# A change to a kernel

A Trainium2 kernel in Tile. Each change is traced through the code before it is run; then its result is given, and at the end why.

## The inputs

From the reference program:

~~~python
D_MODEL = 1024
BATCH = 1
SEQ = 128
DEPTH = 2
DEC_BATCH = 1
DEC_SEQ = 512
PAST_LEN = 128
GRID_W = 64
BRANCH_W = 512
N_BRANCH = 3
H_RET = 4
RET_DK = 64
RET_DV = 128
RET_CHUNK = 128
H_DIFF = 4
DIFF_HD = 64
H_MLA = 8
MLA_NOPE = 64
MLA_ROPE = 32
MLA_V = 64
Q_LORA = 384
KV_LORA = 256
MLA_SCALE = (MLA_NOPE + MLA_ROPE) ** -0.5
D_FF = -(-8 * D_MODEL // (3 * 256)) * 256
Q_BLOCK = 128
ROPE_BASE = 10000.0
EPS = 1e-6
IN_SIZES = (H_RET * RET_DK, H_RET * RET_DK, H_RET * RET_DV, H_RET * RET_DV,
            H_DIFF * 2 * DIFF_HD, H_DIFF * 2 * DIFF_HD, H_DIFF * 2 * DIFF_HD,
            Q_LORA, KV_LORA, MLA_ROPE, N_BRANCH * D_MODEL)
N_IN = sum(IN_SIZES)
kernel_name = 'hybrid_ret_diff_mla_dit_step'
~~~

The reference program's inputs, by name, type and shape:

~~~text
x_prompt: float32 [1, 128, 1024]
x_sample: float32 [1, 512, 1024]
state_ret_fwd: float32 [1, 2, 4, 64, 128]
state_ret_bwd: float32 [1, 2, 4, 64, 128]
cache_diff_k: float32 [1, 2, 128, 4, 128]
cache_diff_v: float32 [1, 2, 128, 4, 128]
cache_mla_ckv: float32 [1, 2, 128, 256]
cache_mla_kpe: float32 [1, 2, 128, 32]
c: float32 [1, 1024]
c_ctx: float32 [1024]
norm1_g: float32 [2, 1024]
norm2_g: float32 [2, 1024]
w_ada: float32 [2, 1024, 6144]
b_ada: float32 [2, 6144]
w_in: float32 [2, 1024, 6816]
ret_decay_fwd: float32 [2, 4]
ret_decay_bwd: float32 [2, 4]
diff_lambda: float32 [2, 4, 64]
mla_q_norm: float32 [2, 384]
mla_kv_norm: float32 [2, 256]
w_uq: float32 [2, 384, 768]
w_ukv: float32 [2, 256, 1024]
w_branch: float32 [2, 3, 512, 1024]
w_out: float32 [2, 1024, 1024]
w_ffn_in: float32 [2, 1024, 5632]
w_ffn_out: float32 [2, 2816, 1024]
final_g: float32 [1024]
~~~

## The kernel

This version passes the check below. Parts that the changes do not touch are left out, as marked.

~~~python
import math
from contextlib import ExitStack
import numpy as np
import concourse.bacc as bacc
import concourse.bass as bass
import concourse.tile as tile
from concourse import mybir
from concourse.bass_utils import run_bass_kernel_spmd
F32 = mybir.dt.float32
F32R = mybir.dt.float32r
I32 = mybir.dt.int32
AF = mybir.ActivationFunctionType
ALU = mybir.AluOpType
AX = mybir.AxisListType
PSUM = bass.MemoryType.PSUM
DRAM = bass.MemoryType.DRAM
P = 128
D = 1024
KT = 8
DEPTH = 2
T = 640
TK = 768
NB = 5
HALF = ((0, 256), (256, 384))
D_FF = 2816
FT = 22
EPS = 1e-6
MLA_SCALE = 96.0 ** -0.5
GRID_W = 64
FFN_PARTS = ((0, 8), (8, 16), (16, 22))
C_ID, C_ONE, C_DF, C_DB, C_SEL, C_VEC = 0, 128, 256, 384, 512, 514
C_C64, C_S64, C_C32, C_S32, C_END = 520, 776, 1032, 1160, 1288
V_ADA, V_N1, V_N2, V_FG, V_QN, V_KVN, V_END = 0, 96, 112, 128, 136, 142, 146
R_DEC, R_LAM, R_KVN, R_END = 0, 16, 528, 1040
class Kern:
    def __init__(self, ctx, nc, tc, io):
        self.nc, self.tc, self.io, self.ctx = nc, tc, io, ctx
        self.pe, self.act, self.dve, self.pool = nc.tensor, nc.scalar, nc.vector, nc.gpsimd
        self.gi, self.filling, self.fillers, self.pend = 0, False, [], None
        self.const = self.sb("const", 1)
        self.hp = self.sb("hp", 1)
        self.w = self.sb("w", 4)
        self.sm = self.sb("sm", 3)
        self.ps = ctx.enter_context(tc.tile_pool(name="ps", bufs=1, space=PSUM))
        self.dr = ctx.enter_context(tc.tile_pool(name="dr", bufs=1, space=DRAM))
    def sb(self, name, bufs, ctx=None, side=None):
        kw = {} if side is None else {"side": side}
        return (ctx or self.ctx).enter_context(
            self.tc.tile_pool(name=name, bufs=bufs, reuse_waits="tile", **kw))
    def S(self):
        return self.ps.tile([P, 2, 512], F32, tag="S", name="S", bufs=2)
    def Tp(self):
        return self.ps.tile([P, 512], F32, tag="T", name="Tp", bufs=2)
    def G(self):
        self.gi ^= 1
        tag = "G" if self.gi or self.filling else "O"
        return self.ps.tile([P, 512], F32, tag=tag, name="G", bufs=1)
    def O(self):
        return self.ps.tile([P, 512], F32, tag="O", name="O", bufs=1)
    def later(self, stage):
        if self.pend is not None:
            self.pend()
        self.pend = stage
    def plan(self, points, *gens):
        order = sorted(((i + 0.5) / n, j) for j, (_, n) in enumerate(gens) for i in range(n))
        self.fillers = [gens[j][0] for _, j in order]
        self.points, self.point, self.done, self.total = points, 0, 0, len(order)
    def fill(self):
        self.point += 1
        self.filling = True
        while self.done < min(self.total, -(-self.total * self.point // self.points)):
            next(self.fillers[self.done])
            self.done += 1
        self.filling = False
    def flush(self):
        while self.done < self.total:
            next(self.fillers[self.done])
            self.done += 1
    def split_hi(self, hi, src, eng=None):
        (eng or self.act).copy(hi, src)
    def split_lo(self, lo, src, hi, eng=None):
        (eng or self.dve).tensor_tensor(lo, src, hi.bitcast(F32), op=ALU.subtract)
    def load_w(self, src, cols):
        raw = self.w.tile([P, cols], F32, tag="raw", name="raw", bufs=3)
        self.nc.sync.dma_start(out=raw, in_=src)
        hi = self.w.tile([P, cols], F32R, tag="whi", name="whi")
        lo = self.w.tile([P, cols], F32R, tag="wlo", name="wlo")
        self.split_hi(hi, raw)
        self.split_lo(lo, raw, hi)
        return hi, lo
    def mm3(self, out, steps):
        n = len(steps)
        for i, (lh, ll, rh, rl) in enumerate(steps):
            self.pe.matmul(out, lh, rh, start=i == 0, stop=False)
            self.pe.matmul(out, lh, rl, start=False, stop=False)
            self.pe.matmul(out, ll, rh, start=False, stop=i == n - 1)
    def rsqrt(self, out, ssq, n, mul, mul2=1.0):
        v = self.sm.tile([P, n], F32, tag="rs_v", name="rs_v")
        a = self.sm.tile([P, n], F32, tag="rs_a", name="rs_a")
        y = self.sm.tile([P, n], F32, tag="rs_y", name="rs_y")
        self.dve.tensor_scalar(v, ssq, mul, EPS, op0=ALU.mult, op1=ALU.add)
        self.dve.tensor_scalar(y.bitcast(I32), v.bitcast(I32), 1, None, op0=ALU.arith_shift_right)
        self.dve.tensor_scalar(y.bitcast(I32), y.bitcast(I32), -1, 0x5F3759DF, op0=ALU.mult, op1=ALU.add)
        for it in range(4):
            self.dve.tensor_tensor(a, y, y, op=ALU.mult)
            self.dve.scalar_tensor_tensor(a, a, -0.5, v, op0=ALU.mult, op1=ALU.mult)
            self.dve.scalar_tensor_tensor(out if it == 3 else y, a, 1.5, y, op0=ALU.add, op1=ALU.mult)
        if mul2 != 1.0:
            self.dve.tensor_scalar(out, out, mul2, None, op0=ALU.mult)
    def load_small(self, pool, shape, src, name, bufs=None, eng=None):
        t = pool.tile(shape, F32, tag=name, name=name, bufs=bufs)
        (eng or self.pool).dma_start(out=t, in_=src)
        return t
    def setup(self):
        nc, io = self.nc, self.io
        self.cond = self.load_small(self.const, [P, KT, 2], io["cond"], "cond")
        self.ct = self.load_small(self.const, [P, C_END], io["consts"], "ct", eng=nc.scalar)
        self.pv = self.load_small(self.const, [P, V_END], io["pvec"], "pv", eng=nc.scalar)
        self.rows_dec = self.load_small(self.const, [P, 16], io["rows"][:, R_DEC:R_DEC + 16], "rdec")
        ct = self.ct
        self.ident = ct[:, C_ID:C_ID + 128]
        self.ones = ct[:, C_ONE:C_ONE + 128]
        self.eps = self.const.tile([P, 1], F32, name="epsc")
        self.dve.memset(self.eps, EPS)
        self.cs = self.const.tile([P, KT, 32], F32, name="cs")
        self.dve.memset(self.cs, 0.0)
        th = self.sm.tile([P, KT, 2], F32, tag="th", name="th")
        self.act.activation(th, self.cond, AF.Tanh, scale=0.5)
        self.dve.scalar_tensor_tensor(th, th, 1.0, self.cond, op0=ALU.add, op1=ALU.mult)
        self.dve.tensor_scalar(self.cs[:, :, 0:2], th, 0.5, None, op0=ALU.mult)
        x = self.rows_dec
        lg = self.const.tile([P, 16], F32, name="lg")
        e = self.sm.tile([P, 16], F32, tag="ls_e", name="ls_e")
        s = self.sm.tile([P, 16], F32, tag="ls_s", name="ls_s")
        s2 = self.sm.tile([P, 16], F32, tag="ls_s2", name="ls_s2")
        q = self.sm.tile([P, 16], F32, tag="ls_q", name="ls_q")
        d = self.dve
        self.act.activation(e, x, AF.Abs)
        self.act.activation(e, e, AF.Exp, scale=-1.0)
        d.tensor_scalar(s, e, 2.0, None, op0=ALU.add)
        d.reciprocal(s, s)
        d.tensor_tensor(s, s, e, op=ALU.mult)
        d.tensor_tensor(s2, s, s, op=ALU.mult)
        d.tensor_scalar(q, s2, 1.0 / 19.0, 1.0 / 17.0, op0=ALU.mult, op1=ALU.add)
        for k in (15, 13, 11, 9, 7, 5, 3, 1):
            d.tensor_tensor(q, q, s2, op=ALU.mult)
            d.tensor_scalar(q, q, 1.0 / k, None, op0=ALU.add)
        d.tensor_tensor(q, q, s, op=ALU.mult)
        d.tensor_scalar(e, x, 0.0, None, op0=ALU.min)
        d.scalar_tensor_tensor(lg, q, -2.0, e, op0=ALU.mult, op1=ALU.add)
        self.lg = lg
    def ada(self, l, chunks):
        if not hasattr(self, "mod"):
            self.mod = {}
        if l not in self.mod:
            self.mod[l] = self.const.tile([P, 48, 2], F32, name=f"mod{l}")
        mod = self.mod[l]
        for j in chunks:
            ps = self.G()
            for i in range(4):
                raw = self.w.tile([P, 2, 512], F32, tag="raw", name="rawa", bufs=3)
                self.nc.sync.dma_start(out=raw, in_=self.io["w_ada"][l, j, i])
                for kk in range(2):
                    k = 2 * i + kk
                    g = k % 4
                    self.pe.matmul(ps[32 * g:32 * g + 32, :], self.cs[:, k, :], raw[:, kk, :],
                                   start=k < 4, stop=k >= 4, tile_position=(0, 32 * g))
            r = self.w.tile([P, 512], F32, tag="raw", name="ada_r", bufs=3)
            self.act.copy(r, ps)
            ps2 = self.G()
            for c in range(4):
                self.pe.matmul(ps2[:, 2 * c:2 * c + 2], r[:, 128 * c:128 * c + 128],
                               self.ct[:, C_SEL:C_SEL + 2], start=True, stop=True)
            b = self.pv[:, V_ADA + 48 * l + 4 * j:V_ADA + 48 * l + 4 * j + 4]
            self.dve.tensor_tensor(mod[:, 4 * j:4 * j + 4, :], ps2[:, 0:8].rearrange("p (a b) -> p a b", b=2),
                                   b.unsqueeze(2).to_broadcast([P, 4, 2]), op=ALU.add)
            yield 1
    def mod_scale(self, l, which):
        a = self.const.tile([P, KT, 2], F32, tag=f"A{which}", name=f"A{which}_{l}", bufs=2)
        sc = self.mod[l][:, 24 * which + 8:24 * which + 16, :]
        g = self.pv[:, (V_N1 if which == 0 else V_N2) + 8 * l:][:, 0:8]
        self.dve.scalar_tensor_tensor(a, sc, 1.0, g.unsqueeze(2).to_broadcast([P, KT, 2]), op0=ALU.add, op1=ALU.mult)
        return a
    def groups(self, h):
        return ((0, 0, 128), (1, 128, 256)) if h == 0 else ((1, 0, 384),)
    def norm_rstd(self, h, x, pool):
        n = HALF[h][1]
        ss = pool.tile([P, 384], F32, tag="nss", name="nss", bufs=2)
        for k in range(KT):
            if k == 0:
                self.act.activation(ss[:, :n], x[:, k, :], AF.Square)
            else:
                sq = pool.tile([P, 384], F32, tag="nsq", name="nsq", bufs=2)
                self.act.activation(sq[:, :n], x[:, k, :], AF.Square)
                self.dve.tensor_tensor(ss[:, :n], ss[:, :n], sq[:, :n], op=ALU.add)
        ps = self.O()
        self.pe.matmul(ps[:, :n], self.ones, ss[:, :n], start=True, stop=True)
        r = pool.tile([P, 384], F32, tag="nr", name="nr", bufs=2)
        self.act.preload_act_table_set("natural_log_exp_and_others")
        self.act.activation(r[:, :n], ps[:, :n], AF.Ln, scale=1.0 / D, bias=self.eps)
        self.act.activation(r[:, :n], r[:, :n], AF.Exp, scale=-0.5)
        return r
    def norm(self, l, which, h, x, a, pool):
        n = HALF[h][1]
        r = self.norm_rstd(h, x, pool)
        hi = self.hp.tile([P, KT, n], F32R, tag=f"h{h}hi", name=f"h{h}hi")
        lo = self.hp.tile([P, KT, n], F32R, tag=f"h{h}lo", name=f"h{h}lo")
        sh = self.mod[l][:, 24 * which:24 * which + 8, :]
        for k in range(KT):
            t = pool.tile([P, 384], F32, tag="nt", name="nt", bufs=2)
            u = pool.tile([P, 384], F32, tag="nu", name="nu", bufs=2)
            self.dve.tensor_tensor(t[:, :n], x[:, k, :], r[:, :n], op=ALU.mult)
            for g, c0, c1 in self.groups(h):
                self.act.activation(u[:, c0:c1], t[:, c0:c1], AF.Identity, scale=a[:, k, g:g + 1], bias=sh[:, k, g:g + 1])
            self.split_hi(hi[:, k, :], u[:, :n])
            self.split_lo(lo[:, k, :], u[:, :n], hi[:, k, :])
        return hi, lo
    def load_x(self, pool, src):
        x = []
        for h in (0, 1):
            t = pool.tile([P, KT, HALF[h][1]], F32, tag=f"x{h}", name=f"x{h}", bufs=1)
            self.pool.dma_start(out=t, in_=src[h])
            x.append(t)
        return x
    def tok(self, act, k, b):
        h, o = (0, 128 * b) if b < 2 else (1, 128 * b - 256)
        hi, lo = act[h]
        return hi[:, k, o:o + 128], lo[:, k, o:o + 128]
    def a_gemm(self, ps, act, b, units):
        steps = []
        for hi, lo, k0, nk in units:
            for kk in range(nk):
                sh, sl = self.tok(act, k0 + kk, b)
                steps.append((sh, sl, hi[:, kk, :], lo[:, kk, :]))
        self.mm3(ps, steps)
    def load_a(self, src, npieces, nk, n):
        units = []
        for i in range(npieces):
            hi, lo = self.load_w(src[i], nk * n)
            units.append((hi.rearrange("p (k n) -> p k n", k=nk), lo.rearrange("p (k n) -> p k n", k=nk), i * nk, nk))
        return units
    def rope(self, pool, out, x, b, nb, nh, hd, tag="avs"):
        cc, ss = (C_C64, C_S64) if hd == 64 else (C_C32, C_S32)
        hh = hd // 2
        c = self.ct[:, cc + hd * b:cc + hd * (b + nb)].rearrange("p (a d) -> p a d", a=nb).unsqueeze(2).to_broadcast([P, nb, nh, hd])
        s = self.ct[:, ss + hd * b:ss + hd * (b + nb)].rearrange("p (a d) -> p a d", a=nb).unsqueeze(2)
        n = nb * nh * hd
        t, u = (pool.tile([P, n], F32, tag=tag, name="rp", bufs=2).rearrange("p (a h d) -> p a h d", a=nb, h=nh) for _ in range(2))
        d = self.dve
        d.tensor_tensor(t, x, c, op=ALU.mult)
        d.tensor_tensor(u[:, :, :, 0:hh], x[:, :, :, hh:hd], s[:, :, :, 0:hh].to_broadcast([P, nb, nh, hh]), op=ALU.mult)
        d.tensor_tensor(u[:, :, :, hh:hd], x[:, :, :, 0:hh], s[:, :, :, hh:hd].to_broadcast([P, nb, nh, hh]), op=ALU.mult)
        d.tensor_tensor(out, t, u, op=ALU.add)
    def softmax(self, sv, p, z, scale):
        mx = self.sm.tile([P, 1], F32, tag="mx", name="mx", bufs=4)
        self.dve.tensor_reduce(mx, sv, axis=AX.XY if len(sv.shape) == 3 else AX.X, op=ALU.max)
        self.dve.tensor_scalar(mx, mx, -scale, None, op0=ALU.mult)
        self.act.activation(p, sv, AF.Exp, bias=mx, scale=scale, accum_out=z)
        self.dve.reciprocal(z, z)
    def mla(self, l, act, yraw, pool):
        nc, io = self.nc, self.io
        d, a = self.dve, self.act
        ckpe = self.load_small(pool, [P, 32], io["ckpe"][l], "ckpe")
        ss = pool.tile([P, 3, NB], F32, name="mss")
        rs = pool.tile([P, 2, NB], F32, name="mrs")
        at_ = pool.tile([P, 2, NB, 336], F32, tag="vhl", name="mat")
        at = [at_[:, g] for g in range(2)]
        junk = pool.tile([P, 336], F32, tag="pth", name="mjunk", bufs=2)
        cq = (pool.tile([P, 3, T], F32R, name="cqh"), pool.tile([P, 3, T], F32R, name="cql"))
        ck = (pool.tile([P, 2, TK], F32R, name="ckh"), pool.tile([P, 2, TK], F32R, name="ckl"))
        NK = 3
        kts = [pool.tile([P, 2, TK], F32R, name=f"kt{i}") for i in range(NK)]
        for g in range(2):
            units = self.load_a(io["w_mla"][l, g], 4, 2, 336)
            for b in range(NB):
                ps = self.G()
                self.a_gemm(ps[:, :336], act, b, units)
                a.copy(at[g][:, b, :], ps[:, :336])
                for i, c0, c1 in (((0, 0, 256), (1, 288, 336)) if g == 0 else ((2, 0, 336),)):
                    a.activation(junk[:, 0:c1 - c0], at[g][:, b, c0:c1], AF.Square, accum_out=ss[:, i, b:b + 1])
            if g == 0:
                self.rsqrt(rs[:, 0, :], ss[:, 0, :], NB, 1.0 / 256)
                kp = pool.tile([P, 6, 32], F32, name="kp")
                a.copy(kp[:, 0, :], at[0][:, 0, 256:288])
                a.copy(kp[:, 1, :], ckpe)
                self.rope(pool, kp[:, 2:6, :].unsqueeze(2), at[0][:, 1:5, 256:288].unsqueeze(2), 0, 4, 1, 32)
                nc.gpsimd.dma_start(out=io["nkpe"][l], in_=kp[:, 0, :])
                for j in range(2):
                    t = self.Tp()
                    for i in range(3):
                        self.pe.transpose(t[0:32, 128 * i:128 * i + 128], kp[:, 3 * j + i, :], self.ident)
                    cs = slice(384 * j, 384 * j + 384)
                    k0 = kts[0]
                    self.split_hi(k0[64:96, 0, cs], t[0:32, 0:384])
                    self.split_lo(k0[64:96, 1, cs], t[0:32, 0:384], k0[64:96, 0, cs])
                    for k1 in kts[1:]:
                        d.tensor_copy(k1[64:96, :, cs], k0[64:96, :, cs].bitcast(F32))
                cckv = self.load_small(pool, [P, 256], io["cckv"][l], "avs", bufs=2)
                kvrow = self.load_small(pool, [P, 256], io["rows"][:, R_KVN + 256 * l:R_KVN + 256 * (l + 1)], "avs", bufs=2)
                for b in range(-1, NB):
                    if b < 0:
                        src = cckv
                    else:
                        src = pool.tile([P, 256], F32, tag="ptl", name="ckvn", bufs=2)
                        d.tensor_scalar(src, at[0][:, b, 0:256], rs[:, 0, b:b + 1], None, op0=ALU.mult)
                    if b == 0:
                        o = pool.tile([P, 256], F32, tag="pth", name="ckvo", bufs=2)
                        d.tensor_tensor(o, src, kvrow, op=ALU.mult)
                        nc.gpsimd.dma_start(out=io["nckv"][l], in_=o)
                    t = self.Tp()
                    c0 = 128 if b < 0 else (0 if b == 0 else 128 * (b + 1))
                    for k in range(2):
                        self.pe.transpose(t[:, 128 * k:128 * k + 128], src[:, 128 * k:128 * k + 128], self.ident)
# ... lines 314 to 322 left out
            else:
                d.tensor_tensor(ss[:, 1, :], ss[:, 1, :], ss[:, 2, :], op=ALU.add)
                self.rsqrt(rs[:, 1, :], ss[:, 1, :], NB, 1.0 / 384)
                for b in range(NB):
                    src = pool.tile([P, 384], F32, tag="ptl", name="cqn", bufs=2)
# ... lines 328 to 337 left out
        qp = pool.tile([P, NB, 256], F32, name="qp")
# ... lines 339 to 349 left out
        QH = ((0, 384), (384, 256))
        def v_proj(j):
            v = pool.tile([P, 6, 4, 2, 64], F32R, tag="vhl", name="vhl")
            wh, wl = self.load_w(io["w_v"][l, j], 512)
            for b in range(6):
                ps = self.G()
                self.mm3(ps[:, :256], [(ck[0][:, k, 128 * b:128 * b + 128], ck[1][:, k, 128 * b:128 * b + 128],
                                        wh[:, 256 * k:256 * k + 256], wl[:, 256 * k:256 * k + 256]) for k in range(2)])
                s = ps[:, :256].rearrange("p (h r) -> p h r", r=64)
                self.split_hi(v[:, b, :, 0, :], s)
                self.split_lo(v[:, b, :, 1, :], s, v[:, b, :, 0, :])
            return v
        def k_proj(pr):
            wh, wl = wu[pr] = self.load_w(io["w_qk"][l, pr], 640)
            ps = self.S()
            for j in range(2):
                self.mm3(ps[:, j, :384], [(wh[:, 384 + 128 * k:512 + 128 * k], wl[:, 384 + 128 * k:512 + 128 * k],
                                           ck[0][:, k, 384 * j:384 * j + 384], ck[1][:, k, 384 * j:384 * j + 384]) for k in range(2)])
            for e in range(2):
                kt = kts[(2 * pr + e) % NK]
                hv = kt[0:64, 0, :].rearrange("p (a n) -> p a n", a=2)
                self.split_hi(hv, ps[64 * e:64 * e + 64, :, :384])
                self.split_lo(kt[0:64, 1, :].rearrange("p (a n) -> p a n", a=2), ps[64 * e:64 * e + 64, :, :384], hv)
        def q_proj(pr, j):
# ... lines 374 to 381 left out
            for e in range(2):
                qt = qts[pr, e, j] = pool.tile([P, 2, n], F32R, tag="qt", name="qt", bufs=4)
# ... lines 384 to 406 left out
    def mla_scores(self, o, qt, q0, kt, k0, n):
        q = [qt[0:96, i, q0:q0 + 128] for i in range(2)]
        k = [kt[0:96, i, k0:k0 + n] for i in range(2)]
        self.mm3(o, [(q[0], q[1], k[0], k[1])])
    def mla_av(self, pool, v, hh, blks, pt, n, y):
        o = self.O()
        m = len(blks)
        for i, kb in enumerate(blks):
            hi, lo = pt(i)
            vv = v[:, kb, hh, :, :].rearrange("p a r -> p (a r)")
            self.pe.matmul(o[:, :n], vv, hi, start=i == 0, stop=False)
            self.pe.matmul(o[:, :n], vv, lo, start=False, stop=i == m - 1)
        s1 = pool.tile([64, 256], F32, tag="avs", name="avs", bufs=2)
        self.act.copy(s1[:, :n], o[64:128, :n])
        self.dve.tensor_tensor(y, o[0:64, :n], s1[:, :n], op=ALU.add)
    def mla_head(self, pool, qt, q0, kt, v, hh, y):
        ps = []
        for i in range(2):
            S = self.S()
            for j in range(2):
                self.mla_scores(S[:, j, 0:320], qt, q0 + 128 * i, kt, 128 + 320 * j, 320)
            p = pool.tile([P, T], F32, tag="p", name="p", bufs=4)
            z = self.sm.tile([P, 1], F32, tag="z", name="z", bufs=4)
# ... lines 430 to 433 left out
        def second():
            pts = []
            for k0, nk in ((0, 2), (2, 2), (4, 1)):
# ... lines 437 to 441 left out
                ph = pool.tile([P, 512], F32R, tag="pth", name="pth", bufs=2)
                pl = pool.tile([P, 512], F32R, tag="ptl", name="ptl", bufs=2)
# ... lines 444 to 450 left out
    def mla_prompt(self, pool, qt, kt, v, hh, y):
        S = self.S()
        ps = []
        for e in range(2):
            self.mla_scores(S[:, e, 0:128], qt[e], 0, kt[e], 0, 128)
            p = pool.tile([P, T], F32, tag="p", name="pp", bufs=4)
            z = self.sm.tile([P, 1], F32, tag="z", name="z", bufs=4)
# ... lines 458 to 460 left out
        def second():
            t = self.Tp()
            for e in range(2):
                self.pe.transpose(t[:, 128 * e:128 * e + 128], ps[e][:, :128], self.ident)
            ph = pool.tile([P, 512], F32R, tag="pth", name="pth", bufs=2)
            pl = pool.tile([P, 512], F32R, tag="ptl", name="ptl", bufs=2)
            self.split_hi(ph[:, :256], t[:, :256])
            self.split_lo(pl[:, :256], t[:, :256], ph[:, :256])
            for e in range(2):
                cs = slice(128 * e, 128 * e + 128)
                self.mla_av(pool, v, hh + e, (0,), lambda i: (ph[:, cs], pl[:, cs]), 128, y[64 * e:64 * e + 64, 0:128])
        self.later(second)
    def diff(self, l, act, yhi, ylo, ctx):
        nc, io = self.nc, self.io
# ... lines 475 to 478 left out
        pr_ = pool.tile([P, 2, 64], F32, tag="ra", name="lpr", bufs=2)
        d.tensor_tensor(pr_, lr[:, 0:4:2, :], lr[:, 1:4:2, :], op=ALU.mult)
        ls = pool.tile([P, 2], F32, name="lsum")
        d.tensor_reduce(ls, pr_, axis=AX.X, op=ALU.add)
        a.activation(ls, ls, AF.Exp)
        nlam = pool.tile([P, 1], F32, name="nlam")
# ... lines 485 to 488 left out
        def build(hd):
            hp, h = divmod(hd, 2)
            hs = slice(128 * h, 128 * h + 128)
            V[hd] = pool.tile([P, 6, 128], F32, tag="V", name="V", bufs=2)
            nc.gpsimd.dma_start(out=V[hd][:, 1, :], in_=io["cdv"][l, :, 128 * hd:128 * hd + 128])
            dv = self.dproj[hp, 2][:, :, hs]
            nc.gpsimd.dma_start(out=V[hd][:, 0, :], in_=dv[:, 0, :])
            nc.gpsimd.dma_start(out=V[hd][:, 2:6, :], in_=dv[:, 1:5, :])
            nc.gpsimd.dma_start(out=io["ndv"][l, :, 128 * hd:128 * hd + 128], in_=V[hd][:, 0, :])
            k1 = K1[hd] = pool.tile([P, 2, TK], F32R, tag="K1", name="K1", bufs=2)
            k2 = K2[hd] = pool.tile([P, TK], F32R, tag="K2", name="K2", bufs=2)
            r = pool.tile([P, 6, 128], F32, tag="ra", name="rk", bufs=2)
            nc.gpsimd.dma_start(out=r[:, 0, :], in_=self.dproj[hp, 1][:, 0, hs])
            nc.gpsimd.dma_start(out=r[:, 1, :], in_=io["cdk"][l, :, 128 * hd:128 * hd + 128])
            nc.gpsimd.dma_start(out=r[:, 2:6, :], in_=self.dproj[hp, 1][:, 1:5, hs])
            nc.gpsimd.dma_start(out=io["ndk"][l, :, 128 * hd:128 * hd + 128], in_=r[:, 0, :])
            rv = r.rearrange("p a (c d) -> p a c d", c=2)
            self.rope(pool, rv[:, 2:6], rv[:, 2:6], 0, 4, 2, 64, tag="rp")
            for j in range(3):
                x = rv[:, 2 * j:2 * j + 2]
                kh = pool.tile([P, 2, 2, 2, 64], F32R, tag="kh", name="kh", bufs=2)
                kl = pool.tile([P, 2, 2, 64], F32R, tag="kl", name="kl", bufs=2)
                for i in range(2):
                    a.copy(kh[:, i], x[:, i].unsqueeze(2).to_broadcast([P, 2, 2, 64]))
                self.split_lo(kl, x, kh[:, :, :, 0, :])
                t, t2 = self.Tp(), self.Tp()
                for i in range(2):
                    for c in range(2):
                        self.pe.transpose(t[:, 256 * c + 128 * i:256 * c + 128 * i + 128], kh[:, i, c].rearrange("p a r -> p (a r)").bitcast(F32), self.ident)
                    self.pe.transpose(t2[:, 128 * i:128 * i + 128], kl[:, i].rearrange("p a r -> p (a r)").bitcast(F32), self.ident)
                cs = slice(256 * j, 256 * j + 256)
                a.copy(k1[:, :, cs], t.rearrange("p (c n) -> p c n", c=2))
                d.tensor_copy(k2[:, cs], t2[:, 0:256])
            q = Q[hd] = pool.tile([P, 2, T], F32R, tag="Q", name="Q", bufs=2)
            r = pool.tile([P, 6, 128], F32, tag="ra", name="rq", bufs=2)
            nc.gpsimd.dma_start(out=r[:, 0:5, :], in_=self.dproj[hp, 0][:, :, hs])
            rv = r.rearrange("p a (c d) -> p a c d", c=2)
            self.rope(pool, rv[:, 1:5], rv[:, 1:5], 0, 4, 2, 64, tag="rp")
            for b0, nb in ((0, 1), (1, 2), (3, 2)):
                x = rv[:, b0:b0 + nb]
                qs = pool.tile([P, 2, 4, 64], F32R, tag="kh", name="qs", bufs=2)
                a.copy(qs[:, 0:nb, 0:4:3, :], x)
                self.split_lo(qs[:, 0:nb, 1:3, :], x, qs[:, 0:nb, 0:4:3, :])
                t = self.Tp()
                for i in range(nb):
                    for c in range(2):
                        self.pe.transpose(t[:, 256 * c + 128 * i:256 * c + 128 * i + 128],
                                          qs[:, i, 2 * c:2 * c + 2, :].rearrange("p a r -> p (a r)").bitcast(F32), self.ident)
                a.copy(q[:, :, 128 * b0:128 * (b0 + nb)], t.rearrange("p (c n) -> p c n", c=2)[:, :, 0:128 * nb])
# ... lines 538 to 543 left out
    def diff_proj(self, l, act, pool):
        self.dproj = {}
        for hp in range(2):
            for kind in (1, 0, 2):
                self.dproj[hp, kind] = self.dr.tile([P, NB, 256], F32, tag=f"dp{hp}{kind}", name="dproj", bufs=1)
        for hp in range(2):
            for kind in (1, 0, 2):
                units = self.load_a(self.io["w_diff"][l, hp, kind], 2, 4, 256)
                for b in range(NB):
                    ps = self.G()
                    self.a_gemm(ps[:, :256], act, b, units)
                    r = pool.tile([P, 256], F32, tag="stg", name="stg", bufs=2)
# ... lines 556 to 558 left out
    def diff_head(self, pool, Q, K1, K2, V, nlam, lam_init, yhi, ylo):
        d, a, pe = self.dve, self.act, self.pe
        osb = pool.tile([P, NB, 128], F32, tag="osb", name="osb", bufs=1)
        ssq = self.sm.tile([P, NB], F32, tag="dssq", name="dssq", bufs=2)
        for b in (1, 2, 3, 4, 0):
# ... lines 564 to 566 left out
            for c in range(2):
                S = self.S()
# ... lines 569 to 573 left out
                p = pool.tile([P, T], F32, tag="p", name="dp", bufs=4)
                z = self.sm.tile([P, 1], F32, tag="z", name="z", bufs=4)
# ... lines 576 to 583 left out
            aw = pool.tile([P, T], F32, tag="aw", name="aw", bufs=1)
# ... lines 585 to 588 left out
    def diff_av(self, pool, b, nk, kb0, aw, V, osb, ssq):
        d, a, pe = self.dve, self.act, self.pe
        if True:
            at = pool.tile([P, T], F32, tag="at", name="at", bufs=2)
# ... lines 593 to 601 left out
            junk = self.sm.tile([P, 128], F32, tag="djunk", name="djunk", bufs=1)
            a.activation(junk, osb[:, b, :], AF.Square, accum_out=ssq[:, b:b + 1])
    def diff_end(self, pool, osb, ssq, lam_init, yhi, ylo):
        d, a, pe = self.dve, self.act, self.pe
        r = self.sm.tile([P, NB], F32, tag="drs", name="drs", bufs=2)
# ... lines 607 to 617 left out
    def ret(self, l, act, yraw, ctx):
        nc, io = self.nc, self.io
# ... lines 620 to 624 left out
        Dm = pool.tile([P, 4, 128], F32, name="Dm")
# ... lines 626 to 630 left out
        vec = pool.tile([P, 6, 4], F32, name="rvec")
# ... lines 632 to 637 left out
        qkT = pool.tile([P, 2, 2, T], F32, name="qkT")
        QX = pool.tile([P, 4, T - 128], F32, name="QX")
        V = pool.tile([P, NB, 512], F32, name="rV")
        SG = pool.tile([P, NB, 512], F32, name="rSG")
        S0 = pool.tile([P, 4, 4, 128], F32, name="rS")
# ... lines 643 to 650 left out
        for which in (1, 0):
            units = self.load_a(io["w_ret"][l, which], 2, 4, 256)
            for b in range(NB):
                ps = self.G()
                self.a_gemm(ps[:, :256], act, b, units)
                r = pool.tile([P, 256], F32, tag="rr", name="rr", bufs=2)
# ... lines 657 to 667 left out
                kx = pool.tile([P, 4, 2, 64], F32, tag="kx", name="kx", bufs=1)
# ... lines 669 to 678 left out
                if b == 0:
                    so = pool.tile([P, 512], F32, tag="ry", name="rso", bufs=1)
# ... lines 681 to 691 left out
        for j in range(2):
            units = self.load_a(io["w_ret"][l, 4 + j], 2, 4, 256)
            for b in range(NB):
                ps = self.G()
                self.a_gemm(ps[:, :256], act, b, units)
                th = pool.tile([P, 256], F32, tag="rth", name="rth", bufs=1)
                a.activation(th, ps[:, :256], AF.Tanh, scale=0.5)
                d.scalar_tensor_tensor(SG[:, b, 256 * j:256 * j + 256], th, 1.0, ps[:, :256], op0=ALU.add, op1=ALU.mult)
        for b in range(NB):
            self.fill()
            sc = self.S()
            bs = slice(128 * b, 128 * b + 128)
# ... lines 704 to 706 left out
            sd = pool.tile([P, 4, 128], F32, tag="rsd", name="rsd", bufs=1)
# ... lines 708 to 715 left out
            st = self.sm.tile([P, 4, 6], F32, tag="rst", name="rst", bufs=2)
            mv = self.sm.tile([P, 4, 2], F32, tag="rmv", name="rmv", bufs=2)
# ... lines 718 to 720 left out
            rs = self.sm.tile([P, 4], F32, tag="rrs", name="rrs", bufs=2)
            self.rsqrt(rs, mv[:, :, 1], 4, 1.0)
            y = pool.tile([P, 512], F32, tag="ry", name="ry", bufs=1)
# ... lines 724 to 729 left out
            a.copy(yraw[:, :, bs], t.rearrange("p (c n) -> p c n", c=4))
    def y_split(self, yhi, ylo, yraw):
        for k in range(4):
            self.split_hi(yhi[:, k, :], yraw[:, k, :])
            self.split_lo(ylo[:, k, :], yraw[:, k, :], yhi[:, k, :])
    def b_steps(self, wh, wl, c0, nk, act, h, k0=0):
        hi, lo = act[h]
        return [(wh[:, c0 + 128 * k:c0 + 128 * k + 128], wl[:, c0 + 128 * k:c0 + 128 * k + 128],
                 hi[:, k0 + k, :], lo[:, k0 + k, :]) for k in range(nk)]
    def branch_first(self, l, g, yhi, ylo, m):
        ya = [(yhi[:, :, o:o + n], ylo[:, :, o:o + n]) for o, n in HALF]
        for n in range(0, KT, 2):
            u = self.load_w(self.io["w_branch"][l, g, n // 2], 1024)
            for i in range(2):
                for h in (0, 1):
                    w = HALF[h][1]
                    ps = self.G()
                    self.mm3(ps[:, :w], self.b_steps(*u, 512 * i, 4, ya, h))
                    (self.act.copy if h else self.dve.tensor_copy)(m[h][:, n + i, :], ps[:, :w])
    def gates(self, l, g, act, m, pool):
        for n in range(KT):
            u = self.load_w(self.io["w_gate"][l, g, n], 1024)
            for h in (0, 1):
                w = HALF[h][1]
                ps = self.G()
                self.mm3(ps[:, :w], self.b_steps(*u, 0, KT, act, h))
                t = pool.tile([P, 384], F32, tag="gt", name="gt", bufs=2)
                self.act.activation(t[:, :w], ps[:, :w], AF.Tanh, scale=0.5)
                self.dve.scalar_tensor_tensor(m[h][:, n, :], t[:, :w], 1.0, m[h][:, n, :], op0=ALU.add, op1=ALU.mult)
                yield 1
    def branch(self, l, g, act, yhi, ylo, m, pool, last):
        io, d = self.io, self.dve
        ya = [(yhi[:, :, o:o + n], ylo[:, :, o:o + n]) for o, n in HALF]
        gu, bu = {}, {}
        def unit(n, h):
            w = HALF[h][1]
            gps = self.G()
            self.mm3(gps[:, :w], self.b_steps(*gu[n], 0, KT, act, h))
            t = pool.tile([P, 384], F32, tag="gt", name="gt", bufs=2)
            self.act.activation(t[:, :w], gps[:, :w], AF.Tanh, scale=0.5)
            bps = self.G()
            self.mm3(bps[:, :w], self.b_steps(*bu[n // 2], 512 * (n % 2), 4, ya, h))
            mv = m[h][:, n, :]
            d.scalar_tensor_tensor(t[:, :w], t[:, :w], 1.0, bps[:, :w], op0=ALU.add, op1=ALU.mult)
            d.tensor_tensor(mv, mv, t[:, :w], op=ALU.add)
        def load(n):
            gu[n] = self.load_w(io["w_gate"][l, g, n], 1024)
            if n % 2 == 0:
                bu[n // 2] = self.load_w(io["w_branch"][l, g, n // 2], 1024)
        for n in range(6):
            load(n)
            for h in (0, 1):
                unit(n, h)
                yield 1
        load(6)
        load(7)
        for h in (0, 1):
            unit(6, h)
            yield 1
            unit(7, h)
            if last:
                last(h)
            yield 1
    def m_split(self, m, h):
        n = HALF[h][1]
        hi = self.hp.tile([P, KT, n], F32R, tag=f"h{h}hi", name=f"m{h}hi")
        lo = self.hp.tile([P, KT, n], F32R, tag=f"h{h}lo", name=f"m{h}lo")
        for k in range(KT):
            self.act.activation(hi[:, k, :], m[h][:, k, :], AF.Copy, scale=0.5)
            self.dve.scalar_tensor_tensor(lo[:, k, :], m[h][:, k, :], 0.5, hi[:, k, :].bitcast(F32), op0=ALU.mult, op1=ALU.subtract)
        return hi, lo
    def x_add(self, l, which, x, h, n, ps):
        g = self.mod[l][:, 24 * which + 16:24 * which + 24, :]
        for gi, c0, c1 in self.groups(h):
            self.dve.scalar_tensor_tensor(x[h][:, n, c0:c1], ps[:, c0:c1], g[:, n, gi:gi + 1], x[h][:, n, c0:c1], op0=ALU.mult, op1=ALU.add)
    def out_proj(self, l, act, x, done):
        wu = {}
        def unit(n, h):
            w = HALF[h][1]
            ps = self.G()
            self.mm3(ps[:, :w], self.b_steps(*wu[n], 0, KT, act, h))
            self.x_add(l, 0, x, h, n, ps)
        for n in range(6):
            wu[n] = self.load_w(self.io["w_out"][l, n], 1024)
            for h in (0, 1):
                unit(n, h)
        wu[6] = self.load_w(self.io["w_out"][l, 6], 1024)
        wu[7] = self.load_w(self.io["w_out"][l, 7], 1024)
        for h in (0, 1):
            unit(6, h)
            unit(7, h)
            done(h)
    def ffn(self, l, act, x, pool, done):
        io = self.io
        g = {}
        wu = {}
        def up(f, h):
            w = HALF[h][1]
            o = HALF[h][0]
            pa = self.G()
            self.mm3(pa[:, :w], self.b_steps(*wu[f, 0], 0, KT, act, h))
            pb = self.G()
            self.mm3(pb[:, :w], self.b_steps(*wu[f, 1], 0, KT, act, h))
            s = pool.tile([P, 384], F32, tag="fs", name="fs", bufs=2)
            self.act.activation(s[:, :w], pa[:, :w], AF.Silu)
            self.dve.tensor_tensor(s[:, :w], s[:, :w], pb[:, :w], op=ALU.mult)
            self.split_hi(g[f][0][:, o:o + w], s[:, :w])
            self.split_lo(g[f][1][:, o:o + w], s[:, :w], g[f][0][:, o:o + w])
        def load(f):
            for j in range(2):
                wu[f, j] = self.load_w(io["w_ffn_in"][l, f, j], 1024)
            g[f] = (pool.tile([P, T], F32R, tag="ghi", name="ghi", bufs=14), pool.tile([P, T], F32R, tag="glo", name="glo", bufs=14))
        for pi, (f0, f1) in enumerate(FFN_PARTS):
            lastp = pi == len(FFN_PARTS) - 1
            f = f0
            if pi == 0:
                load(0)
                load(1)
                for h in (0, 1):
                    up(0, h)
                    up(1, h)
                f = 2
            for f in range(f, f1):
                load(f)
                for h in (0, 1):
                    up(f, h)
            nf = f1 - f0
            du = {}
            def down(n, h):
                o, w = HALF[h]
                ps = self.G()
                wh, wl = du[n]
                self.mm3(ps[:, :w], [(wh[:, 128 * i:128 * i + 128], wl[:, 128 * i:128 * i + 128],
                                      g[f0 + i][0][:, o:o + w], g[f0 + i][1][:, o:o + w]) for i in range(nf)])
                self.x_add(l, 1, x, h, n, ps)
            def dload(n):
                du[n] = self.load_w(io["w_ffn_out"][l, n][:, 128 * f0:128 * f1], 128 * nf)
            for n in range(KT - 2 if lastp else KT):
                dload(n)
                for h in (0, 1):
                    down(n, h)
            if lastp:
                dload(6)
                dload(7)
                for h in (0, 1):
                    down(6, h)
                    down(7, h)
                    done(h)
    def final(self, h, x, pool):
        n = HALF[h][1]
        r = self.norm_rstd(h, x, pool)
        for k in range(KT):
            t = pool.tile([P, 384], F32, tag="nt", name="nt", bufs=2)
            self.dve.scalar_tensor_tensor(t[:, :n], x[:, k, :], self.pv[:, V_FG + k:V_FG + k + 1], r[:, :n], op0=ALU.mult, op1=ALU.mult)
            self.nc.sync.dma_start(out=self.io[f"y{h}"][:, k, :], in_=t[:, :n])
    def run(self):
        io = self.io
        self.setup()
        for _ in self.ada(0, range(4)):
            pass
        xsrc = [io["x0"], io["x1"]]
        xctx = ExitStack()
        xp = self.sb("x", 1, xctx, "right")
        x = self.load_x(xp, xsrc)
        A0 = self.mod_scale(0, 0)
        act = [self.norm(0, 0, h, x[h], A0, xp) for h in (0, 1)]
        for l in range(DEPTH):
            if l > 0:
                xsrc = []
                for h in (0, 1):
                    dt = self.dr.tile([P, KT, HALF[h][1]], F32, name=f"xs{h}")
                    self.pool.dma_start(out=dt, in_=x[h])
                    xsrc.append(dt)
            xctx.close()
            yctx = ExitStack()
            yp = self.sb("ym", 1, yctx, "right")
            yraw = yp.tile([P, 4, T], F32, name="yraw")
            with ExitStack() as c2:
                pool = self.sb("mla", 1, c2)
                self.plan(32, (self.diff_proj(l, act, pool), 30), *([(self.ada(0, range(4, 12)), 8)] if l == 0 else []))
                self.mla(l, act, yraw, pool)
                self.flush()
            if l == 0:
                A1 = self.mod_scale(0, 1)
            mctx = ExitStack()
            mp = self.sb("m", 1, mctx)
            m = [mp.tile([P, KT, HALF[h][1]], F32, name=f"m{h}") for h in (0, 1)]
            yhi = mp.tile([P, 4, T], F32R, name="yhi")
            ylo = mp.tile([P, 4, T], F32R, name="ylo")
            self.y_split(yhi, ylo, yraw)
            yctx.close()
            self.branch_first(l, 2, yhi, ylo, m)
            self.plan(20, (self.gates(l, 2, act, m, mp), 16), *([(self.ada(1, range(8)), 8)] if l == 0 else []))
            with ExitStack() as c2:
                self.diff(l, act, yhi, ylo, c2)
                self.flush()
            self.plan(5, (self.branch(l, 1, act, yhi, ylo, m, mp, None), 16), *([(self.ada(1, range(8, 12)), 4)] if l == 0 else []))
            yctx = ExitStack()
            yp = self.sb("ym", 1, yctx, "right")
            yraw = yp.tile([P, 4, T], F32, name="yraw")
            with ExitStack() as c2:
                self.ret(l, act, yraw, c2)
                self.flush()
            self.y_split(yhi, ylo, yraw)
            yctx.close()
            xctx = ExitStack()
            xp = self.sb("x", 1, xctx, "right")
            x = self.load_x(xp, xsrc)
            mact = {}
            def mdone(h):
                mact[h] = self.m_split(m, h)
            for _ in self.branch(l, 0, act, yhi, ylo, m, mp, mdone):
                pass
            mctx.close()
            act2 = {}
            def odone(h):
                act2[h] = self.norm(l, 1, h, x[h], A1, xp)
            self.out_proj(l, mact, x, odone)
            nxt = {}
            if l == 0:
                A0 = self.mod_scale(1, 0)
                A1 = self.mod_scale(1, 1)
            def fdone(h):
                if l == 0:
                    nxt[h] = self.norm(1, 0, h, x[h], A0, xp)
                else:
                    self.final(h, x[h], xp)
            with ExitStack() as c3:
                fp = self.sb("ffn", 1, c3)
                self.ffn(l, act2, x, fp, fdone)
            act = nxt
        xctx.close()
def consts():
    f = np.float32
    i = np.arange(128)
    c = np.zeros((128, C_END), f)
    c[:, C_ID:C_ID + 128] = np.eye(128)
    c[:, C_ONE:C_ONE + 128] = 1.0
    dist = i[None, :] - i[:, None]
    c[:, C_DF:C_DF + 128] = np.maximum(dist, 0)
    c[:, C_DB:C_DB + 128] = np.maximum(-dist, 0)
    for r in range(2):
        c[r::32, C_SEL + r] = 1.0
    c[:, C_VEC + 0] = i + 1
    c[:, C_VEC + 1] = 128 - i
    c[:, C_VEC + 2] = 127 - i
    c[:, C_VEC + 3] = i
    t = np.arange(512)
    row, col = (t // GRID_W).astype(f), (t % GRID_W).astype(f)
    for hd, cc, cs in ((64, C_C64, C_S64), (32, C_C32, C_S32)):
        nf = hd // 4
        inv = (f(10000.0) ** (-np.arange(nf, dtype=f) / f(nf))).astype(f)
        ang = np.concatenate([row[:, None] * inv, col[:, None] * inv], axis=-1).astype(f)
        co, si = np.cos(ang).astype(f), np.sin(ang).astype(f)
        cf = np.concatenate([co, co], axis=-1).reshape(4, 128, hd)
        sf = np.concatenate([-si, si], axis=-1).reshape(4, 128, hd)
        for b in range(4):
            c[:, cc + hd * b:cc + hd * (b + 1)] = cf[b]
            c[:, cs + hd * b:cs + hd * (b + 1)] = sf[b]
    return c
def ntiles(w):
    k, n = w.shape
    return w.reshape(k // 128, 128, n // 128, 128).transpose(2, 1, 0, 3).reshape(n // 128, 128, k)
def pieces(w, nk):
    k, n = w.shape
    return w.reshape(k // 128 // nk, nk, 128, n).transpose(0, 2, 1, 3).reshape(k // 128 // nk, 128, nk * n)
def layout(inputs):
    g = {k: np.asarray(v) for k, v in inputs.items()}
    c = np.ascontiguousarray
    out = {}
    xt = np.concatenate([g["x_prompt"][0], g["x_sample"][0]], axis=0).T.reshape(KT, 128, T).transpose(1, 0, 2)
    out["x0"], out["x1"] = c(xt[:, :, :256]), c(xt[:, :, 256:])
    out["cond"] = c(np.stack([g["c_ctx"], g["c"][0]], axis=-1).reshape(KT, 128, 2).transpose(1, 0, 2))
    out["consts"] = consts()
    cols = []
    for a in [g["b_ada"][l] for l in range(DEPTH)] + [g[n][l] for n in ("norm1_g", "norm2_g") for l in range(DEPTH)] + [g["final_g"]] \
            + [g["mla_q_norm"][l] for l in range(DEPTH)] + [g["mla_kv_norm"][l] for l in range(DEPTH)]:
        cols.append(a.reshape(-1, 128).T)
    out["pvec"] = c(np.concatenate(cols, axis=1))
    rows = [np.concatenate([g["ret_decay_fwd"][l], g["ret_decay_bwd"][l]]) for l in range(DEPTH)] \
        + [g["diff_lambda"][l].reshape(-1) for l in range(DEPTH)] + [g["mla_kv_norm"][l] for l in range(DEPTH)]
    out["rows"] = c(np.broadcast_to(np.concatenate(rows)[None, :], (128, R_END)))
    out["cckv"], out["ckpe"] = c(g["cache_mla_ckv"][0]), c(g["cache_mla_kpe"][0])
    out["cdk"], out["cdv"] = c(g["cache_diff_k"][0].reshape(DEPTH, 128, 512)), c(g["cache_diff_v"][0].reshape(DEPTH, 128, 512))
    st = np.concatenate([g["state_ret_fwd"][0], g["state_ret_bwd"][0]], axis=2)
    out["st"] = c(st.transpose(0, 2, 1, 3).reshape(DEPTH, 128, 512))
    L = range(DEPTH)
    out["w_ada"] = c(np.stack([[pieces(g["w_ada"][l][:, 512 * j:512 * j + 512], 2) for j in range(12)] for l in L]).reshape(DEPTH, 12, 4, 128, 2, 512))
    wi = g["w_in"]
    o = np.cumsum([0, 256, 256, 512, 512, 512, 512, 512, 384, 256, 32, 3072])
    w_mla = [np.concatenate([wi[l][:, o[8]:o[10]], wi[l][:, o[7]:o[8]]], axis=1) for l in L]
    out["w_mla"] = c(np.stack([[pieces(w_mla[l][:, 336 * j:336 * j + 336], 2) for j in range(2)] for l in L]))
    out["w_diff"] = c(np.stack([[[pieces(wi[l][:, o[4 + j] + 256 * hp:o[4 + j] + 256 * hp + 256], 4) for j in range(3)] for hp in range(2)] for l in L]))
    out["w_ret"] = c(np.stack([[pieces(wi[l][:, 256 * j:256 * j + 256], 4) for j in range(6)] for l in L]))
    out["w_gate"] = c(np.stack([ntiles(wi[l][:, o[10]:]).reshape(3, 8, 128, 1024) for l in L]))
    uq = g["w_uq"].reshape(DEPTH, 384, 8, 96)
    ukv = g["w_ukv"].reshape(DEPTH, 256, 8, 128)
    out["w_qp"] = c(np.stack([pieces(uq[l, :, :, 64:].reshape(384, 256), 3)[0] for l in L]))
    out["w_v"] = c(np.stack([[pieces(ukv[l, :, 4 * j:4 * j + 4, 64:].reshape(256, 256), 2)[0] for j in range(2)] for l in L]))
    out["w_qk"] = c(np.stack([[np.concatenate([ntiles(uq[l, :, 2 * j:2 * j + 2, :64].reshape(384, 128))[0],
                                               ntiles(ukv[l, :, 2 * j:2 * j + 2, :64].reshape(256, 128))[0]], axis=1) for j in range(4)] for l in L]))
    out["w_branch"] = c(np.stack([[ntiles(g["w_branch"][l, b]).reshape(4, 2, 128, 512).transpose(0, 2, 1, 3).reshape(4, 128, 1024) for b in range(3)] for l in L]))
    out["w_out"] = c(np.stack([ntiles(g["w_out"][l]) for l in L]))
    fi = [ntiles(g["w_ffn_in"][l]) for l in L]
    out["w_ffn_in"] = c(np.stack([np.stack([fi[l][:FT], fi[l][FT:]], axis=1) for l in L]))
    out["w_ffn_out"] = c(np.stack([ntiles(g["w_ffn_out"][l]) for l in L]))
    return out
OUTS = {"y0": (128, KT, 256), "y1": (128, KT, 384), "nret": (DEPTH, 128, 512), "ndk": (DEPTH, 128, 512),
        "ndv": (DEPTH, 128, 512), "nckv": (DEPTH, 128, 256), "nkpe": (DEPTH, 128, 32)}
def build(arrays):
    nc = bacc.Bacc("TRN2", target_bir_lowering=False, num_devices=1)
    io = {}
    for name, a in arrays.items():
        io[name] = nc.dram_tensor(name, a.shape, mybir.dt.from_np(a.dtype), kind="ExternalInput").ap()
    for name, shape in OUTS.items():
        io[name] = nc.dram_tensor(name, shape, F32, kind="ExternalOutput").ap()
    with tile.TileContext(nc) as tc, ExitStack() as ctx:
        Kern(ctx, nc, tc, io).run()
    return nc
def unpack(r):
    c = np.ascontiguousarray
    yt = np.concatenate([r["y0"], r["y1"]], axis=2).transpose(2, 1, 0).reshape(T, D)
    nret = r["nret"].reshape(DEPTH, 2, 64, 4, 128).transpose(1, 0, 3, 2, 4)
    return (c(yt[None, :128]), c(yt[None, 128:]), c(nret[0][None]), c(nret[1][None]),
            c(r["ndk"].reshape(1, DEPTH, 128, 4, 128)), c(r["ndv"].reshape(1, DEPTH, 128, 4, 128)),
            c(r["nckv"][None]), c(r["nkpe"][None]))
def kernel(**inputs):
    arrays = layout(inputs)
    nc = build(arrays)
    r = run_bass_kernel_spmd(nc, [arrays], core_ids=[0])
    return unpack(r.results[0])
~~~

## The check

Each version is built for the chip and then run in the instruction-level simulator with its race detector on. The run must end, and the outputs must be finite and agree with the reference within bounds. A version can fail by a data race, a semaphore race, a deadlock, NaN or inf, wrong values, a read of memory that it has not written, or a refusal by the build. The simulator fills memory that was never written with NaN and refuses most reads of bytes that still belong to an earlier tile. Tile gives a tile its slot at its first write; tiles of one tag take their slots in the order in which the code first writes them, while other ready work may be reordered; a deadlock over slots is found when the kernel is built. The race detector takes semaphore waits and drains, with what follows from them, as order. Queue order serves between TensorE's matmuls and transposes, except in the row-tile case below; on another engine it does not order a compute instruction's write after an earlier compute instruction's read, whatever the distance. It also counts as data races, when nothing orders them, two engines on one PSUM bank and 32-partition quadrant, reads included; two matmuls from different row tiles of one tiling mode into one bank and quadrant; and two Pool instructions in which different Q7 cores both read or both write the same 16 partitions, the cores being counted from each operand's start partition. A wait on an engine's compute instruction covers its earlier compute instructions. Most reads of SBUF or PSUM bytes last written under another tensor's name are refused, padding included.

## Change 1, to the kernel above

~~~diff
--- before.py
+++ after.py
@@ -39,7 +39,7 @@
         self.gi, self.filling, self.fillers, self.pend = 0, False, [], None
         self.const = self.sb("const", 1)
         self.hp = self.sb("hp", 1)
-        self.w = self.sb("w", 4)
+        self.w = self.sb("w", 3)
         self.sm = self.sb("sm", 3)
         self.ps = ctx.enter_context(tc.tile_pool(name="ps", bufs=1, space=PSUM))
         self.dr = ctx.enter_context(tc.tile_pool(name="dr", bufs=1, space=DRAM))
~~~

### Trace

1. The diff has one hunk. `self.w = self.sb("w", 4)` becomes `self.sb("w", 3)`, which changes the default slot count of pool `w`. Tags that state their own count keep it: `raw` has `bufs=3` in `load_w` and in `ada`. Tags without one are `whi` and `wlo`, both in `load_w`, so each falls from four slots to three. No PSUM bank, shape, index or DRAM tensor is altered.

2. Space: the largest `cols` passed to `load_w` in the printed lines is 1024, which is 4 KiB per partition per slot. One slot fewer on two tags releases about 8 KiB. The footprint shrinks, so no lack of space can come from this hunk.

3. First use of the tags in program order. `run` calls `setup`, then `ada(0, range(4))`. In `ada` the pool is used only as `tag="raw", ... bufs=3`, so this part is unchanged. `load_x`, `mod_scale` and `norm` use `xp`, `const`, `hp` and PSUM. The first printed `load_w` calls of layer 0 are therefore in `mla`.

4. How many pairs must be live there? The line is `units = self.load_a(io["w_mla"][l, g], 4, 2, 336)`. `load_a` runs `for i in range(npieces)` with `npieces` = 4 and collects every result before it returns. For g = 0:
   - i = 0 takes `whi` slot 0 and `wlo` slot 0;
   - i = 1 takes slot 1 of each;
   - i = 2 takes slot 2 of each;
   - i = 3 needs a fourth `whi`; only three exist, so its first write, `split_hi(hi, raw)`, must wait until the tile of piece 0 is released.
   The `raw` tag is not the obstacle: its slot for piece 0 is free once `split_hi` and `split_lo` of piece 0 have run.

5. What releases piece 0? Every reader of it, and the last of these are the matmuls of `for b in range(NB): ps = self.G(); self.a_gemm(ps[:, :336], act, b, units)` with NB = 5. `a_gemm` builds eight steps, k = 0..7, from the four pieces, two each. Piece 0 is read at k = 0 and 1 for every b from 0 to 4.

6. Can the scheduler move those matmuls ahead of piece 3? It may reorder ready work, so the question is whether all five blocks could do k = 0 and 1 early. Each block accumulates in its own `G()` tile. `G` alternates tags `"G"` and `"O"` outside fillers, each with `bufs=1`. Blocks 0 and 1 can start in the two banks. Block 2 takes the tag of block 0, so its first write waits for the release of block 0's tile. That release follows `a.copy(at[g][:, b, :], ps[:, :336])`, which reads the complete sum. The sum closes with `stop=i == n - 1` at k = 7, and k = 6 and 7 read piece 3.

7. The cycle then reads: piece 3 `whi` first write → slot of piece 0 → block 4's (already block 2's) reads of piece 0 → PSUM slot of block 0 → `a.copy` of block 0 → matmuls at k = 6 and 7 → piece 3. Each link is a data or slot dependency and none depends on issue order, so no schedule breaks it. With four slots, piece 3 had its own and the chain was open. Could a filler help? No: `fill` only adds work and releases no piece of this call, and no filler appears between the printed `load_a` and the block loop.

8. Remaining places, briefly.
   - `w_diff` and `w_ret` call `load_a` with two pieces, which fits in three.
   - In `branch`, `load(6)` takes a gate pair and a `w_branch` pair and `load(7)` takes one gate pair: three live, just fitting.
   - `out_proj` ends with two live, as does the last part of `ffn_out`.
   - `ffn` with `load(0); load(1)` takes four pairs, and `wu[0, 0]` is last read by `up(0, 1)`, written after `up(1, 0)`. That read needs only the `pa` bank, which `up(1, 0)` might free early, so this place is tight but not shown to be a cycle.
   - The bodies of `q_proj` and parts of `mla` are left out; they come after the load in question and do not bear on it.

9. Weighing: a stuck slot dependency at the first `w_mla` load is certain on every schedule and is met before any other `whi` use. It is a cycle over slots, which is found when the kernel is built, before any value or race can be examined. Smaller space rules out a refusal for room. The forecast is a deadlock in the build, at the fourth `whi` tile of `mla` in layer 0, g = 0.

Verdict before the run: it deadlocks (chance of passing: 2 in 100).

### Result

The version deadlocked.

~~~text
DeadlockException: Deadlock detected!
Tile whi_436 (needed by I-438, InstTensorCopy from kernel.py::80) is waiting for a slot of tag 'whi' (without tag= or offset=, a tile's tag is its name) of pool 'w' (bufs=3); all of that tag's slots are held by whi_418, whi_424, whi_430.
Tile raw_695 (needed by I-696, InstDMACopy from kernel.py::85) is waiting for a slot of tag 'raw' (without tag= or offset=, a tile's tag is its name) of pool 'w' (bufs=3); all of that tag's slots are held by raw_434, raw_683, raw_689.
Tile G_496 (needed by I-497, InstMatmult from kernel.py::94) is waiting for a slot of tag 'G' (without tag= or offset=, a tile's tag is its name) of pool 'ps' (bufs=1); all of that tag's slots are held by G_440.
Tile G_524 (needed by I-525, InstMatmult from kernel.py::94) is waiting for a slot of tag 'O' of pool 'ps' (bufs=1); all of that tag's slots are held by G_468.
If the tiles on a line above must be live at the same time, raise bufs= for their tag or give some of them another tag.
  line 1058, in kernel: nc = build(arrays)
  line 1046, in build: with tile.TileContext(nc) as tc, ExitStack() as ctx:
~~~

## Trying a fix

Steps 4 to 7 found it: whi_436 is piece 3; whi_418, whi_424 and whi_430 are pieces 0 to 2; G_496 and G_524 wait behind blocks 0 and 1. A repair that keeps the three slots and the tags needs at most three live pairs. Step 8's four-pair opening of `ffn` is mended too.

~~~diff
--- before.py
+++ after.py
@@ -234,7 +234,7 @@
                 steps.append((sh, sl, hi[:, kk, :], lo[:, kk, :]))
         self.mm3(ps, steps)
-    def load_a(self, src, npieces, nk, n):
+    def load_a(self, src, npieces, nk, n, i0=0):
         units = []
-        for i in range(npieces):
+        for i in range(i0, i0 + npieces):
             hi, lo = self.load_w(src[i], nk * n)
             units.append((hi.rearrange("p (k n) -> p k n", k=nk), lo.rearrange("p (k n) -> p k n", k=nk), i * nk, nk))
@@ -272,11 +272,15 @@
         kts = [pool.tile([P, 2, TK], F32R, name=f"kt{i}") for i in range(NK)]
         for g in range(2):
-            units = self.load_a(io["w_mla"][l, g], 4, 2, 336)
-            for b in range(NB):
-                ps = self.G()
-                self.a_gemm(ps[:, :336], act, b, units)
-                a.copy(at[g][:, b, :], ps[:, :336])
-                for i, c0, c1 in (((0, 0, 256), (1, 288, 336)) if g == 0 else ((2, 0, 336),)):
-                    a.activation(junk[:, 0:c1 - c0], at[g][:, b, c0:c1], AF.Square, accum_out=ss[:, i, b:b + 1])
+            for half in range(2):
+                units = self.load_a(io["w_mla"][l, g], 2, 2, 336, 2 * half)
+                for b in range(NB):
+                    ps = self.G()
+                    self.a_gemm(ps[:, :336], act, b, units)
+                    if half == 0:
+                        a.copy(at[g][:, b, :], ps[:, :336])
+                        continue
+                    d.tensor_tensor(at[g][:, b, :], at[g][:, b, :], ps[:, :336], op=ALU.add)
+                    for i, c0, c1 in (((0, 0, 256), (1, 288, 336)) if g == 0 else ((2, 0, 336),)):
+                        a.activation(junk[:, 0:c1 - c0], at[g][:, b, c0:c1], AF.Square, accum_out=ss[:, i, b:b + 1])
             if g == 0:
                 self.rsqrt(rs[:, 0, :], ss[:, 0, :], NB, 1.0 / 256)
@@ -842,13 +846,5 @@
         for pi, (f0, f1) in enumerate(FFN_PARTS):
             lastp = pi == len(FFN_PARTS) - 1
-            f = f0
-            if pi == 0:
-                load(0)
-                load(1)
-                for h in (0, 1):
-                    up(0, h)
-                    up(1, h)
-                f = 2
-            for f in range(f, f1):
+            for f in range(f0, f1):
                 load(f)
                 for h in (0, 1):
~~~

Each half of `w_mla` holds two pairs and its sums leave PSUM before piece 3 needs the slot of piece 0; `at` collects both halves in fp32. No tile grows. The ten added `G()` calls keep the later parity. The main risk is hidden: the `diff_proj` filler likely holds two pairs across its blocks while `k_proj` and `v_proj` take others, so three slots may lock again in left-out lines. Chance of passing: 66 in 100.

The patched version passed the check.

The run confirms that three slots serve the split load and that the feared lock in the filler did not appear; that fear was a guess at left-out lines. The patch cures the fault and keeps the count of 3; it was not run on a chip. It gives up one PSUM sum per block and, in `ffn`, the interleaved opening. No run tested the `ffn` hunk alone, so its need is not proven.

## Why change 1 failed

Deciding rule, from the message: a tag's tile waits while all its slots are held. If the readers that would free a slot need, through their own PSUM slots, the tile that waits, the wait cannot end. Before the change the default count of 4 protected these lines: it matched `npieces` = 4, so the whole load was live before any block had to close its sum.

On a chip. The build stops while the instructions are being ordered, so no program exists and nothing reaches a chip.

The trace in hindsight. The forecast was right, by the right cause: step 4 decided it and steps 5 to 7 closed the cycle, and those hold. Step 8 is thin: `w_diff` "fits in three" looks at that load alone, though `diff_proj` is planned as filler inside `mla`, beside the `wu[pr]` and `v_proj` loads. The patched version passed with three slots, so that place holds there. The `ffn` doubt stays open, since the patch reordered its opening and the first run stopped earlier.

To carry over. When a pool's default slot count is lowered, find every tag that inherits it and count the tiles a load collects before their consumer can finish. Then check whether the consumer's accumulators, limited by their own PSUM slots, can let go of the first tile before the last one is loaded.
